# A change to a kernel

A Trainium2 kernel in Tile for eight cores. Each change is traced through the code before it is run; then its result is given, and at the end why.

## The reference

~~~python
import jax, jax.numpy as jnp
from jax import lax
import numpy as np
D_MODEL = 1024
BATCH = 1
SEQ = 512
DEPTH = 1
N_META = 16
D_RNN = 1024
N_RNN_HEADS = 4
RNN_HEAD_DIM = D_RNN // N_RNN_HEADS
RNN_CONV_WIDTH = 4
RG_LRU_C = 8.0
D_CONV = 1024
CONV_WIDTH = 31
D_FF = 2816
FFN_RESIDUAL_WEIGHT = 0.5
EPS = 1e-6
IN_SIZES = (D_RNN, D_RNN, D_CONV, D_CONV, D_MODEL, D_MODEL)
IN_TOTAL = sum(IN_SIZES)
IN_SPLITS = tuple(int(v) for v in np.cumsum(IN_SIZES)[:-1])
kernel_name = "hybrid_rglru_conformer_macaron"
def rmsnorm(x, g):
    xf = x.astype(jnp.float32)
    y = xf * lax.rsqrt(jnp.mean(xf * xf, axis=-1, keepdims=True) + EPS)
    return (y * g.astype(jnp.float32)).astype(x.dtype)
def layernorm(x, g, b):
    xf = x.astype(jnp.float32)
    mu = jnp.mean(xf, axis=-1, keepdims=True)
    var = jnp.mean(jnp.square(xf - mu), axis=-1, keepdims=True)
    y = (xf - mu) * lax.rsqrt(var + EPS)
    return (y * g.astype(jnp.float32) + b.astype(jnp.float32)).astype(x.dtype)
def swiglu_ffn(h, w_gu, w_down):
    gate, up = jnp.split(h @ w_gu, 2, axis=-1)
    return (jax.nn.silu(gate) * up) @ w_down
def causal_depthwise_conv(x, w, b):
    k_width, channels = w.shape
    out = lax.conv_general_dilated(
        x, w[:, None, :].astype(x.dtype), window_strides=(1,), padding=((k_width - 1, 0),),
        dimension_numbers=("NWC", "WIO", "NWC"), feature_group_count=channels)
    return out + b
def rg_lru(x, w_a, b_a, w_x, b_x, lam):
    bsz, t_len, _ = x.shape
    xb = x.reshape(bsz, t_len, N_RNN_HEADS, RNN_HEAD_DIM)
    r = jax.nn.sigmoid((jnp.einsum("bthi,hij->bthj", xb, w_a).reshape(bsz, t_len, D_RNN) + b_a).astype(jnp.float32))
    i = jax.nn.sigmoid((jnp.einsum("bthi,hij->bthj", xb, w_x).reshape(bsz, t_len, D_RNN) + b_x).astype(jnp.float32))
    log_a = -RG_LRU_C * r * jax.nn.softplus(-lam.astype(jnp.float32))
    a = jnp.exp(log_a)
    u = jnp.sqrt(-jnp.expm1(2.0 * log_a)) * (i * x.astype(jnp.float32))
    def combine(left, right):
        a_l, h_l = left
        a_r, h_r = right
        return a_l * a_r, a_r * h_l + h_r
    _, h = lax.associative_scan(combine, (a, u), axis=1)
    return h.astype(x.dtype)
def token_mixer(h, w_in, b_in, rnn_conv_w, rnn_conv_b, rg_w_a, rg_b_a, rg_w_x, rg_b_x, rg_lambda,
                rnn_w_proj, conv_dw_w, conv_dw_b, conv_ln_g, conv_ln_b, conv_w_proj, conv_b_proj, w_out):
    proj = h @ w_in + b_in
    x_rnn, y_rnn, glu_v, glu_g, gate_a, gate_b = jnp.split(proj, IN_SPLITS, axis=-1)
    xr = causal_depthwise_conv(x_rnn, rnn_conv_w, rnn_conv_b)
    xr = rg_lru(xr, rg_w_a, rg_b_a, rg_w_x, rg_b_x, rg_lambda)
    y_a = (xr * jax.nn.gelu(y_rnn)) @ rnn_w_proj
    v = glu_v * jax.nn.sigmoid(glu_g)
    v = causal_depthwise_conv(v, conv_dw_w, conv_dw_b)
    v = jax.nn.silu(layernorm(v, conv_ln_g, conv_ln_b))
    y_b = v @ conv_w_proj + conv_b_proj
    merged = jax.nn.sigmoid(gate_a) * y_a + jax.nn.sigmoid(gate_b) * y_b
    return merged @ w_out
def setup_float32(seed: int = 0) -> dict:
    key = jax.random.key(0)
    ks = iter(jax.random.split(key, 40))
    L = DEPTH
    f32 = jnp.float32
    def nrm(shape, fan_in):
        return jax.random.normal(next(ks), shape, f32) * (fan_in ** -0.5)
    def gain(shape):
        return 1.0 + 0.02 * jax.random.normal(next(ks), shape, f32)
    def bias(shape):
        return 0.01 * jax.random.normal(next(ks), shape, f32)
    x = jax.random.normal(next(ks), (BATCH, SEQ, D_MODEL), f32)
    meta_tokens = jax.random.normal(next(ks), (N_META, D_MODEL), f32)
    u = jax.random.uniform(next(ks), (L, D_RNN), f32, minval=0.9, maxval=0.999)
    s = u ** (1.0 / RG_LRU_C)
    rg_lambda = jnp.log(s) - jnp.log1p(-s)
    return {
        "x": x,
        "meta_tokens": meta_tokens,
        "ffn1_norm": gain((L, D_MODEL)),
        "ffn1_w_gu": nrm((L, D_MODEL, 2 * D_FF), D_MODEL),
        "ffn1_w_down": nrm((L, D_FF, D_MODEL), D_FF),
        "mix_norm": gain((L, D_MODEL)),
        "w_in": nrm((L, D_MODEL, IN_TOTAL), D_MODEL),
        "b_in": bias((L, IN_TOTAL)),
        "rnn_conv_w": nrm((L, RNN_CONV_WIDTH, D_RNN), RNN_CONV_WIDTH),
        "rnn_conv_b": bias((L, D_RNN)),
        "rg_w_a": nrm((L, N_RNN_HEADS, RNN_HEAD_DIM, RNN_HEAD_DIM), RNN_HEAD_DIM),
        "rg_b_a": bias((L, D_RNN)),
        "rg_w_x": nrm((L, N_RNN_HEADS, RNN_HEAD_DIM, RNN_HEAD_DIM), RNN_HEAD_DIM),
        "rg_b_x": bias((L, D_RNN)),
        "rg_lambda": rg_lambda,
        "rnn_w_proj": nrm((L, D_RNN, D_MODEL), D_RNN),
        "conv_dw_w": nrm((L, CONV_WIDTH, D_CONV), CONV_WIDTH),
        "conv_dw_b": bias((L, D_CONV)),
        "conv_ln_g": gain((L, D_CONV)),
        "conv_ln_b": bias((L, D_CONV)),
        "conv_w_proj": nrm((L, D_CONV, D_MODEL), D_CONV),
        "conv_b_proj": bias((L, D_MODEL)),
        "w_out": nrm((L, D_MODEL, D_MODEL), D_MODEL),
        "ffn2_norm": gain((L, D_MODEL)),
        "ffn2_w_gu": nrm((L, D_MODEL, 2 * D_FF), D_MODEL),
        "ffn2_w_down": nrm((L, D_FF, D_MODEL), D_FF),
        "final_norm": gain((D_MODEL,)),
    }
def reference_float32(x, meta_tokens, ffn1_norm, ffn1_w_gu, ffn1_w_down, mix_norm, w_in, b_in,
              rnn_conv_w, rnn_conv_b, rg_w_a, rg_b_a, rg_w_x, rg_b_x, rg_lambda, rnn_w_proj,
              conv_dw_w, conv_dw_b, conv_ln_g, conv_ln_b, conv_w_proj, conv_b_proj, w_out,
              ffn2_norm, ffn2_w_gu, ffn2_w_down, final_norm):
    bsz = x.shape[0]
    meta = jnp.broadcast_to(meta_tokens.astype(x.dtype)[None], (bsz, N_META, x.shape[-1]))
    h = jnp.concatenate([meta, x], axis=1)
    for l in range(DEPTH):
        h = h + FFN_RESIDUAL_WEIGHT * swiglu_ffn(rmsnorm(h, ffn1_norm[l]), ffn1_w_gu[l], ffn1_w_down[l])
        h = h + token_mixer(rmsnorm(h, mix_norm[l]), w_in[l], b_in[l], rnn_conv_w[l], rnn_conv_b[l],
                            rg_w_a[l], rg_b_a[l], rg_w_x[l], rg_b_x[l], rg_lambda[l], rnn_w_proj[l],
                            conv_dw_w[l], conv_dw_b[l], conv_ln_g[l], conv_ln_b[l], conv_w_proj[l],
                            conv_b_proj[l], w_out[l])
        h = h + FFN_RESIDUAL_WEIGHT * swiglu_ffn(rmsnorm(h, ffn2_norm[l]), ffn2_w_gu[l], ffn2_w_down[l])
    return rmsnorm(h, final_norm)[:, N_META:, :]
_drawn_inputs = setup_float32
def setup_float32(seed=0):
    import zlib
    import numpy as np
    out = dict(_drawn_inputs(seed))
    spreads = {}
    factors = {'ffn1_norm': 6.797,
     'mix_norm': 6.013,
     'b_in': 10.436,
     'rnn_conv_b': 13.279,
     'rg_b_a': 64.0,
     'rg_b_x': 53.579,
     'conv_dw_b': 64.0,
     'conv_ln_g': 64.0,
     'conv_ln_b': 200.0,
     'conv_b_proj': 200.0,
     'ffn2_norm': 22.102,
     'final_norm': 21.979}
    for name, (base, spread) in spreads.items():
        noise = np.random.default_rng([zlib.crc32(name.encode()), seed]).standard_normal(out[name].shape)
        drawn = base * np.exp(spread * noise) if base else spread * noise
        out[name] = __import__('jax').numpy.asarray(drawn.astype(out[name].dtype))
    for name, factor in factors.items():
        out[name] = (out[name] * factor).astype(out[name].dtype)
    return out
def setup_inputs():
    return {k: jnp.asarray(v).astype(jnp.bfloat16) for k, v in setup_float32(0).items()}
def reference(**inputs):
    out = reference_float32(**{k: v.astype(jnp.float32) for k, v in inputs.items()})
    return jax.tree.map(lambda v: v.astype(jnp.bfloat16), out)
~~~

## The kernel

This version passes the check below.

~~~python
import concourse.bass as bass
from concourse import mybir
BF = mybir.dt.bfloat16
F32 = mybir.dt.float32
I32 = mybir.dt.int32
A = mybir.AluOpType
F = mybir.ActivationFunctionType
ALL = ("core_a", "core_b", "hbm")
HEAD = ("core_a", "core_b")
G8 = [list(range(8))]
EPS = 1e-6
P = 128
NB = 33
TH = 8 * NB
FF = 352
MS = [(0, 128), (128, 128), (256, 96)]
(V_G1, V_GM, V_LG, V_LB, V_CBP, V_G2, V_GF) = (0, 8, 16, 24, 32, 40, 48)
V_BX, V_B = 56, 58
V_RCB, V_RCW, V_DWB, V_BA, V_BI, V_LAM, V_DW = 63, 65, 73, 74, 75, 76, 77
NV = 108
def input_shard_spec():
    return {
        "ffn1_w_down": (None, ALL, None),
        "ffn2_w_down": (None, ALL, None),
        "rnn_conv_w": (None, None, HEAD),
        "rnn_conv_b": (None, HEAD),
        "rg_w_a": (None, HEAD, None, "hbm"),
        "rg_w_x": (None, HEAD, None, "hbm"),
        "rg_b_a": (None, ALL),
        "rg_b_x": (None, ALL),
        "rg_lambda": (None, ALL),
        "conv_dw_w": (None, None, ALL),
        "conv_dw_b": (None, ALL),
    }
def kernel(tc, ins, outs):
    nc = tc.nc
    out = outs[0]
    spid = nc.sync.partition_id()
    apid = nc.scalar.partition_id()
    vpid = nc.vector.partition_id()
    with tc.sbuf_pool(name="w", bufs=1) as wp, tc.sbuf_pool(name="s", bufs=1) as sp, tc.sbuf_pool(
        name="t", bufs=2
    ) as tp, tc.sbuf_pool(name="b", bufs=2) as bp, tc.sbuf_pool(name="u", bufs=1) as up, tc.psum_pool(name="mm", bufs=5) as mmp, tc.psum_pool(name="sm", bufs=2) as smp, tc.psum_pool(
        name="st", bufs=1
    ) as stp:
        def mm_tile(name="mm", dt=F32, n=512):
            return mmp.tile([P, n], dt, name=name, tag="mm")
        x, meta = ins["x"], ins["meta_tokens"]
        xt = [[sp.tile([88, 1024], BF, name=f"x{h}{i}") for i in range(3)] for h in range(2)]
        rows = sp.tile([P, P], BF, name="rows")
        nc.gpsimd.memset(rows[:], 0.0)
        def load_x(h):
            for i in range(3):
                t0 = h * TH + i * 88 - 16
                if t0 < 0:
                    nc.sync.dma_start(out=xt[h][i][0:16, :], in_=meta[:, :])
                    nc.sync.dma_start(out=xt[h][i][16:88, :], in_=x[0, 0:72, :])
                else:
                    nc.sync.dma_start(out=xt[h][i][:], in_=x[0, t0 : t0 + 88, :])
        load_x(0)
        def vrow(r, src, n):
            nc.scalar.dma_start(out=rows[r : r + n, :], in_=src)
        def v8(name):
            a = ins[name]
            a = a[0, :] if len(a.shape) == 2 else a[:]
            return a.rearrange("(c p) -> c p", p=P)
        vrow(V_G1, v8("ffn1_norm"), 8)
        b_in = ins["b_in"][0, :]
        vrow(V_BX, b_in[bass.ds((apid // 2) * 256, 256)].rearrange("(c p) -> c p", p=P), 2)
        vrow(V_B, b_in.rearrange("(s n) -> s n", s=6)[1:6, bass.ds(apid * 128, 128)], 5)
        vrow(V_GM, v8("mix_norm"), 8)
        vrow(V_LG, v8("conv_ln_g"), 8)
        vrow(V_LB, v8("conv_ln_b"), 8)
        vrow(V_CBP, v8("conv_b_proj"), 8)
        vrow(V_G2, v8("ffn2_norm"), 8)
        vrow(V_GF, v8("final_norm"), 8)
        vrow(V_RCB, v8("rnn_conv_b"), 2)
        vrow(V_RCW, ins["rnn_conv_w"][0].rearrange("k (c p) -> (k c) p", p=P), 8)
        vrow(V_DWB, ins["conv_dw_b"][:, :], 1)
        vrow(V_BA, ins["rg_b_a"][:, :], 1)
        vrow(V_BI, ins["rg_b_x"][:, :], 1)
        vrow(V_LAM, ins["rg_lambda"][:, :], 1)
        vrow(V_DW, ins["conv_dw_w"][0], 31)
        def load_w(name, src, k, n, tag=None):
            t = wp.tile([P, k, n], BF, name=name, tag=tag or name)
            nc.sync.dma_start(out=t[:], in_=src.rearrange("(k p) n -> p k n", p=P))
            return t
        def load_ffn(pre):
            w = ins[pre + "_w_gu"][0]
            wg = load_w(pre + "g", w[:, bass.ds(spid * FF, FF)], 8, FF, "fg")
            wu = load_w(pre + "u", w[:, bass.ds(spid * FF + 2816, FF)], 8, FF, "fu")
            wd = wp.tile([P, 3, 1024], BF, name=pre + "d", tag="fd")
            def down():
                d = ins[pre + "_w_down"][0]
                nc.sync.dma_start(out=wd[:, 0:2, :], in_=d[0:256, :].rearrange("(k p) n -> p k n", p=P))
                nc.sync.dma_start(out=wd[0:96, 2, :], in_=d[256:352, :])
            return wg, wu, wd, down
        wg1, wu1, wd1, down1 = load_ffn("ffn1")
        load_x(1)
        down1()
        w_in = ins["w_in"][0]
        def wcol(name, s):
            return load_w(name, w_in[:, bass.ds(spid * 128 + s * 1024, 128)], 8, 128)
        win_g = wcol("win_g", 3)
        win_v = wcol("win_v", 2)
        win_x = load_w("win_x", w_in[:, bass.ds((spid // 2) * 256, 256)], 8, 256)
        rga = load_w("rga", ins["rg_w_a"][0, 0], 2, 128)
        rgx = load_w("rgx", ins["rg_w_x"][0, 0], 2, 128)
        win_y = wcol("win_y", 1)
        win_ga = wcol("win_ga", 4)
        win_gb = wcol("win_gb", 5)
        cbrow = wp.tile([1, 1024], BF, name="cbrow")
        nc.sync.dma_start(out=cbrow[:], in_=ins["conv_b_proj"][:, :])
        wpa = load_w("wpa", ins["rnn_w_proj"][0], 8, 1024)
        wpb = load_w("wpb", ins["conv_w_proj"][0], 8, 1024)
        wo = load_w("wo", ins["w_out"][0], 8, 1024)
        ones = wp.tile([P, P], BF, name="ones")
        nc.vector.memset(ones[:], 1.0)
        ident = wp.tile([P, P], BF, name="ident")
        nc.gpsimd.affine_select(
            ident[:], ones[:], pattern=[[-1, P]], compare_op=A.is_equal, fill=0.0, base=0, channel_multiplier=1
        )
        onesw = up.tile([88, 3, TH], BF, name="onesw")
        nc.vector.memset(onesw[:], 1.0)
        esel = up.tile([88, 3, TH], BF, name="esel")
        nc.gpsimd.affine_select(
            esel[:], onesw[:], pattern=[[88, 3], [-1, TH]], compare_op=A.is_equal, fill=0.0, base=0, channel_multiplier=1
        )
        sel = wp.tile([88, 3, NB], BF, name="sel")
        nc.vector.tensor_copy(sel[:], esel[:, :, bass.ds(vpid * NB, NB)])
        vps = mm_tile("vps", BF, 1024)
        nc.tensor.transpose(vps[:, 0:P], rows[:], ident[:])
        vec = wp.tile([P, P], F32, name="vec")
        nc.vector.tensor_copy(vec[:], vps[:, 0:P])
        def col(i):
            return vec[:, i : i + 1]
        def cb(i, n):
            return vec[:, i : i + 8].unsqueeze(2).broadcast_to([P, 8, n])
        def rsqrt(x_, shape, tag):
            p, n = shape
            xi = x_.bitcast(I32)
            yi = tp.tile([p, n], I32, name="rs_y", tag=tag + "y")
            xh = tp.tile([p, n], F32, name="rs_xh", tag=tag + "xh")
            t = tp.tile([p, n], F32, name="rs_t", tag=tag + "t")
            nc.vector.tensor_scalar(yi[:], xi, 1, None, op0=A.logical_shift_right)
            nc.vector.tensor_scalar(yi[:], yi[:], -1.0, 1597463007.0, op0=A.mult, op1=A.add)
            nc.vector.tensor_scalar(xh[:], x_, -0.5, None, op0=A.mult)
            y = yi[:].bitcast(F32)
            for _ in range(3):
                nc.vector.tensor_tensor(t[:], y, y, op=A.mult)
                nc.vector.tensor_tensor(t[:], t[:], xh[:], op=A.mult)
                nc.vector.scalar_tensor_tensor(out=y, in0=t[:], scalar=1.5, in1=y, op0=A.add, op1=A.mult)
            return y
        xn = [None, None]
        def prep(h):
            ssq = tp.tile([88, 3], F32, name="ssq")
            junk = up.tile([88, 1024], BF, name="junk")
            for i in range(3):
                nc.scalar.activation(junk[:], xt[h][i][:], F.Square, accum_out=ssq[:, i : i + 1])
            ms = tp.tile([88, 3], F32, name="ms")
            nc.vector.tensor_scalar(ms[:], ssq[:], 1.0 / 1024, EPS, op0=A.mult, op1=A.add)
            rstd = rsqrt(ms[:], (88, 3), "r0")
            xT = bp.tile([P, 8, TH], BF, name=f"xT{h}", tag="xT")
            for i in range(3):
                xs = tp.tile([88, 1024], BF, name="xs", tag="xs")
                nc.vector.tensor_scalar(xs[:], xt[h][i][:], rstd[:, i : i + 1], None, op0=A.mult)
                ps = mm_tile("tps", BF, 1024)
                for c in range(8):
                    nc.tensor.transpose(ps[:, c * 88 : (c + 1) * 88], xs[:, c * P : (c + 1) * P], ident[0:88, 0:88])
                nc.vector.tensor_tensor(
                    xT[:, :, i * 88 : (i + 1) * 88],
                    ps[:, 0 : 8 * 88].rearrange("p (c t) -> p c t", c=8),
                    cb(V_G1, 88),
                    op=A.mult,
                )
            xn[h] = xT
        def ffn(h, rhs, wg, wu, wd, tag):
            at = sp.tile([P, 3, TH], BF, name=f"at{tag}{h}")
            for m, (o, n) in enumerate(MS):
                pg = mm_tile("pg")
                pu = mm_tile("pu")
                for k in range(8):
                    nc.tensor.matmul(pg[0:n, 0:TH], wg[:, k, o : o + n], rhs(k), start=k == 0, stop=k == 7)
                sg = tp.tile([P, TH], BF, name="sg")
                nc.scalar.activation(sg[0:n, :], pg[0:n, 0:TH], F.Silu)
                for k in range(8):
                    nc.tensor.matmul(pu[0:n, 0:TH], wu[:, k, o : o + n], rhs(k), start=k == 0, stop=k == 7)
                nc.vector.tensor_tensor(at[0:n, m, :], pu[0:n, 0:TH], sg[0:n, :], op=A.mult)
            dst = bp.tile([P, 8, 8, NB], BF, name=f"dst{tag}{h}", tag="dst")
            for c in range(8):
                pd = mm_tile("pd")
                for m, (o, n) in enumerate(MS):
                    nc.tensor.matmul(
                        pd[:, 0:TH], wd[0:n, m, c * P : (c + 1) * P], at[0:n, m, :], start=m == 0, stop=m == 2
                    )
                src = pd[:, 0:TH].rearrange("p (s t) -> p s t", s=8)
                if c % 2 == 0:
                    nc.scalar.activation(dst[:, :, c, :], src, F.Copy, scale=0.5)
                else:
                    nc.vector.tensor_scalar(dst[:, :, c, :], src, 0.5, None, op0=A.mult)
            rcv = bp.tile([P, 8, TH], BF, name=f"rcv{tag}{h}", tag="rcv")
            a2a(rcv[:], dst[:].rearrange("p s c t -> p s (c t)"), h)
            return rcv
        def a2a(dst, src, h):
            with tc.collective(replica_groups=G8, shared_outs=[dst], sems=1, stream=f"s{h}") as cc:
                inc = cc.remote_dma_broadcast_einops(dst, src, remote_sem=cc.sems[0], rearrange="R p S f -> S p R f")
                cc.wait_inc(cc.sems[0], inc, acquire=[dst])
        def ag(dst, src, h, pat="R p f -> S p R f"):
            with tc.collective(replica_groups=G8, shared_outs=[dst], sems=1, stream=f"s{h}") as cc:
                inc = cc.remote_dma_broadcast_einops(dst, src, remote_sem=cc.sems[0], repeat=pat)
                cc.wait_inc(cc.sems[0], inc, acquire=[dst])
        def norm(ps, gi, name, h, res=True):
            sq = tp.tile([P, TH], BF, name="sq")
            nc.scalar.activation(sq[:], ps, F.Square)
            hg = tp.tile([P, 8, NB], F32, name="hg")
            nc.vector.tensor_tensor(hg[:], ps.rearrange("p (c t) -> p c t", c=8), cb(gi, NB), op=A.mult)
            st = stp.tile([P, 512], F32, name="st", tag="st")
            for c in range(8):
                nc.tensor.matmul(
                    st[:, 0:NB], ones[:], sq[:, c * NB : (c + 1) * NB], start=c == 0, stop=c == 7
                )
            ms = tp.tile([P, NB], F32, name="nms")
            nc.vector.tensor_scalar(ms[:], st[:, 0:NB], 1.0 / 1024, EPS, op0=A.mult, op1=A.add)
            y = rsqrt(ms[:], (P, NB), "rn")
            hn = sp.tile([P, TH], BF, name=f"{name}{h}")
            nc.vector.tensor_tensor(
                hn[:].rearrange("p (c t) -> p c t", c=8), hg[:], y.unsqueeze(1).broadcast_to([P, 8, NB]), op=A.mult
            )
            hr = None
            if res:
                hr = sp.tile([P, TH], BF, name=f"{name}r{h}")
                nc.scalar.copy(hr[:], ps)
            return hn, hr
        hres = [None, None]
        hall = [None, None]
        def post1(h, rcv):
            ps = smp.tile([P, 512], F32, name="sum", tag="sm")
            for r in range(8):
                nc.tensor.matmul(ps[:, 0:TH], ident[:], rcv[:, r, :], start=r == 0, stop=False)
            for c in range(8):
                for i in range(3):
                    nc.tensor.matmul(
                        ps[:, c * NB : (c + 1) * NB],
                        xt[h][i][:, c * P : (c + 1) * P],
                        sel[:, i, :],
                        start=False,
                        stop=c == 7 and i == 2,
                    )
            hn, hres[h] = norm(ps[:, 0:TH], V_GM, "h1", h)
            ha = bp.tile([P, 8, TH], BF, name=f"ha1{h}", tag="ha")
            ag(ha[:], hn[:], h)
            hall[h] = ha
        def rhs_of(ha):
            v = ha[:].rearrange("p r (c t) -> p r c t", c=8)
            return lambda k: v[:, :, k, :]
        vbuf = sp.tile([P, 30 + 2 * TH], BF, name="vbuf")
        xbuf = sp.tile([P, 2, 3 + 2 * TH], BF, name="xbuf")
        nc.gpsimd.memset(vbuf[:, 0:30], 0.0)
        nc.gpsimd.memset(xbuf[:, :, 0:3], 0.0)
        hs = sp.tile([P, 2 * TH], F32, name="hs")
        dconv = wp.tile([P, 31, P], BF, name="dconv")
        dcx = wp.tile([P, 8, P], BF, name="dcx")
        sc4 = wp.tile([P, 8], F32, name="sc4")
        def consts2():
            for k in range(8):
                nc.vector.tensor_scalar(dcx[:, k, :], ident[:], col(V_RCW + k), None, op0=A.mult)
            for k in range(31):
                nc.vector.tensor_scalar(dconv[:, k, :], ident[:], col(V_DW + k), None, op0=A.mult)
            l = col(V_LAM)
            nc.scalar.activation(sc4[:, 4:5], l, F.Abs)
            nc.scalar.activation(sc4[:, 4:5], sc4[:, 4:5], F.Exp, scale=-1.0)
            nc.scalar.activation(sc4[:, 4:5], sc4[:, 4:5], F.Ln, bias=1.0)
            nc.vector.tensor_scalar(sc4[:, 5:6], l, -1.0, 0.0, op0=A.mult, op1=A.max)
            nc.vector.tensor_tensor(sc4[:, 6:7], sc4[:, 4:5], sc4[:, 5:6], op=A.add)
            nc.vector.tensor_scalar(sc4[:, 0:1], sc4[:, 6:7], 4.0, None, op0=A.mult)
            nc.vector.tensor_scalar(sc4[:, 1:2], sc4[:, 6:7], -4.0, None, op0=A.mult)
            nc.vector.tensor_scalar(sc4[:, 2:3], col(V_BA), 0.5, None, op0=A.mult)
            nc.vector.tensor_scalar(sc4[:, 3:4], col(V_BI), 0.5, None, op0=A.mult)
        hb = wp.tile([P, 8], F32, name="hb")
        def consts3():
            nc.vector.tensor_scalar(hb[:, 0:5], vec[:, V_B : V_B + 5], 0.5, None, op0=A.mult)
        def proj(h, w, cols, rhs):
            ps = mm_tile("win")
            for k in range(8):
                nc.tensor.matmul(
                    ps[:, 0:TH].rearrange("p (r t) -> p r t", r=8), w[:, k, cols], rhs(k), start=k == 0, stop=k == 7
                )
            return ps[:, 0:TH]
        full = slice(0, 128)
        rcv2 = [None, None]
        def sig_from_tanh(dst, t):
            nc.vector.tensor_scalar(dst, t, 0.5, 0.5, op0=A.mult, op1=A.add)
        def mixer(h):
            rhs = rhs_of(hall[h])
            o = h * TH
            dst = sp.tile([P, 8, 4, NB], BF, name=f"dm{h}")
            pg = proj(h, win_g, full, rhs)
            tg = tp.tile([P, TH], BF, name="tg")
            nc.scalar.activation(tg[:], pg, F.Tanh, scale=0.5, bias=hb[:, 2:3])
            sig_from_tanh(tg[:], tg[:])
            pv = proj(h, win_v, full, rhs)
            nc.vector.scalar_tensor_tensor(
                out=vbuf[:, 30 + o : 30 + o + TH], in0=pv, scalar=col(V_B + 1), in1=tg[:], op0=A.add, op1=A.mult
            )
            for j in range(2):
                px = proj(h, win_x, slice(j * 128, j * 128 + 128), rhs)
                nc.scalar.activation(xbuf[:, j, 3 + o : 3 + o + TH], px, F.Identity, bias=col(V_BX + j))
            pc = mm_tile("pc")
            for k in range(31):
                nc.tensor.matmul(pc[:, 0:TH], dconv[:, k, :], vbuf[:, o + k : o + k + TH], start=k == 0, stop=k == 30)
            nc.vector.tensor_scalar(
                dst[:, :, 0, :], pc[:, 0:TH].rearrange("p (s t) -> p s t", s=8), col(V_DWB), None, op0=A.add
            )
            xr = tp.tile([P, 2, TH], BF, name="xr")
            for j in range(2):
                px = mm_tile("pxc")
                for k in range(4):
                    nc.tensor.matmul(
                        px[:, 0:TH], dcx[:, 2 * k + j, :], xbuf[:, j, o + k : o + k + TH], start=k == 0, stop=k == 3
                    )
                nc.vector.tensor_scalar(xr[:, j, :], px[:, 0:TH], col(V_RCB + j), None, op0=A.add)
            pr = mm_tile("pr")
            pi = mm_tile("pi")
            for j in range(2):
                nc.tensor.matmul(pr[:, 0:TH], rga[:, j, :], xr[:, j, :], start=j == 0, stop=j == 1)
            for j in range(2):
                nc.tensor.matmul(pi[:, 0:TH], rgx[:, j, :], xr[:, j, :], start=j == 0, stop=j == 1)
            tr = up.tile([P, TH], F32, name="tr")
            nc.scalar.activation(tr[:], pr[:, 0:TH], F.Tanh, scale=0.5, bias=sc4[:, 2:3])
            ti = up.tile([P, TH], F32, name="ti")
            nc.scalar.activation(ti[:], pi[:, 0:TH], F.Tanh, scale=0.5, bias=sc4[:, 3:4])
            th = up.tile([P, TH], F32, name="th")
            nc.scalar.activation(th[:], tr[:], F.Tanh, scale=sc4[:, 0:1], bias=sc4[:, 0:1])
            aa = up.tile([P, TH], F32, name="aa")
            nc.scalar.activation(aa[:], tr[:], F.Exp, scale=sc4[:, 1:2], bias=sc4[:, 1:2])
            a2 = up.tile([P, TH], F32, name="a2")
            nc.scalar.activation(a2[:], aa[:], F.Square)
            nc.vector.scalar_tensor_tensor(out=a2[:], in0=a2[:], scalar=1.0, in1=th[:], op0=A.add, op1=A.mult)
            nc.scalar.activation(a2[:], a2[:], F.Sqrt, scale=0.25)
            ix = up.tile([P, TH], F32, name="ix")
            nc.vector.scalar_tensor_tensor(
                out=ix[:],
                in0=ti[:],
                scalar=1.0,
                in1=xr[:].rearrange("p j t -> p (j t)")[:, bass.ds((vpid % 2) * TH, TH)],
                op0=A.add,
                op1=A.mult,
            )
            nc.vector.tensor_tensor(ix[:], ix[:], a2[:], op=A.mult)
            nc.vector.tensor_tensor_scan(
                out=hs[:, o : o + TH],
                data0=aa[:],
                data1=ix[:],
                initial=0.0 if h == 0 else hs[:, o - 1 : o],
                op0=A.mult,
                op1=A.add,
            )
            py = proj(h, win_y, full, rhs)
            yg = up.tile([P, TH], F32, name="yg")
            nc.scalar.activation(yg[:], py, F.Gelu_apprx_tanh, bias=col(V_B + 0))
            nc.vector.tensor_tensor(
                dst[:, :, 1, :],
                hs[:, o : o + TH].rearrange("p (s t) -> p s t", s=8),
                yg[:].rearrange("p (s t) -> p s t", s=8),
                op=A.mult,
            )
            for q, w in ((0, win_ga), (1, win_gb)):
                pga = proj(h, w, full, rhs)
                tt = tp.tile([P, TH], BF, name="tt")
                nc.scalar.activation(tt[:], pga, F.Tanh, scale=0.5, bias=hb[:, 3 + q : 4 + q])
                sig_from_tanh(dst[:, :, 2 + q, :], tt[:].rearrange("p (s t) -> p s t", s=8))
            r2 = sp.tile([P, 8, 4 * NB], BF, name=f"r2{h}")
            a2a(r2[:], dst[:].rearrange("p s q t -> p s (q t)"), h)
            rcv2[h] = r2
        onesrow = wp.tile([1, NB], BF, name="onesrow")
        nc.vector.memset(onesrow[:], 1.0)
        def tail(h):
            r2 = rcv2[h][:].rearrange("p r (q t) -> p r q t", q=4)
            cv, za, ga, gb = (r2[:, :, q, :] for q in range(4))
            st = stp.tile([P, 512], F32, name="st", tag="st")
            for c in range(8):
                nc.tensor.matmul(st[:, 0:NB], ones[:], cv[:, c, :], start=c == 0, stop=c == 7)
            mean = tp.tile([P, NB], F32, name="mean")
            nc.vector.tensor_scalar(mean[:], st[:, 0:NB], 1.0 / 1024, None, op0=A.mult)
            cen = up.tile([P, 8, NB], F32, name="cen")
            nc.vector.tensor_tensor(cen[:], cv, mean[:].unsqueeze(1).broadcast_to([P, 8, NB]), op=A.subtract)
            sq = tp.tile([P, TH], BF, name="sq2")
            nc.scalar.activation(sq[:], cen[:].rearrange("p c t -> p (c t)"), F.Square)
            st2 = stp.tile([P, 512], F32, name="st2", tag="st")
            for c in range(8):
                nc.tensor.matmul(
                    st2[:, 0:NB], ones[:], sq[:, c * NB : (c + 1) * NB], start=c == 0, stop=c == 7
                )
            nc.vector.tensor_tensor(cen[:], cen[:], cb(V_LG, NB), op=A.mult)
            ms = tp.tile([P, NB], F32, name="lms")
            nc.vector.tensor_scalar(ms[:], st2[:, 0:NB], 1.0 / 1024, EPS, op0=A.mult, op1=A.add)
            y = rsqrt(ms[:], (P, NB), "rl")
            nc.vector.tensor_tensor(cen[:], cen[:], y.unsqueeze(1).broadcast_to([P, 8, NB]), op=A.mult)
            nc.vector.tensor_tensor(cen[:], cen[:], cb(V_LB, NB), op=A.add)
            zb = tp.tile([P, 8, NB], BF, name="zb")
            nc.scalar.activation(zb[:], cen[:], F.Silu)
            pa = smp.tile([P, 512], F32, name="pa", tag="sm")
            for c in range(8):
                for r in range(8):
                    nc.tensor.matmul(
                        pa[:, c * NB : (c + 1) * NB],
                        wpa[:, r, c * P : (c + 1) * P],
                        za[:, r, :],
                        start=r == 0,
                        stop=r == 7,
                    )
            pb = smp.tile([P, 512], F32, name="pb", tag="sm")
            for c in range(8):
                nc.tensor.matmul(
                    pb[:, c * NB : (c + 1) * NB], cbrow[:, c * P : (c + 1) * P], onesrow[:], start=True, stop=False
                )
                for r in range(8):
                    nc.tensor.matmul(
                        pb[:, c * NB : (c + 1) * NB],
                        wpb[:, r, c * P : (c + 1) * P],
                        zb[:, r, :],
                        start=False,
                        stop=r == 7,
                    )
            m1 = up.tile([P, 8, NB], F32, name="m1")
            nc.vector.tensor_tensor(m1[:], pa[:, 0:TH].rearrange("p (c t) -> p c t", c=8), ga, op=A.mult)
            m2 = up.tile([P, 8, NB], F32, name="m2")
            nc.vector.tensor_tensor(m2[:], pb[:, 0:TH].rearrange("p (c t) -> p c t", c=8), gb, op=A.mult)
            mg = tp.tile([P, 8, NB], BF, name="mg")
            nc.vector.tensor_tensor(mg[:], m1[:], m2[:], op=A.add)
            po = smp.tile([P, 512], F32, name="po", tag="sm")
            nc.tensor.matmul(po[:, 0:TH], ident[:], hres[h][:], start=True, stop=False)
            for c in range(8):
                for r in range(8):
                    nc.tensor.matmul(
                        po[:, c * NB : (c + 1) * NB],
                        wo[:, r, c * P : (c + 1) * P],
                        mg[:, r, :],
                        start=False,
                        stop=c == 7 and r == 7,
                    )
            hn, hres[h] = norm(po[:, 0:TH], V_G2, "h2", h)
            ha = bp.tile([P, 8, TH], BF, name=f"ha2{h}", tag="ha")
            ag(ha[:], hn[:], h)
            hall[h] = ha
        def final(h, rcv):
            ps = smp.tile([P, 512], F32, name="fsum", tag="sm")
            nc.tensor.matmul(ps[:, 0:TH], ident[:], hres[h][:], start=True, stop=False)
            for r in range(8):
                nc.tensor.matmul(ps[:, 0:TH], ident[:], rcv[:, r, :], start=False, stop=r == 7)
            hn, _ = norm(ps[:, 0:TH], V_GF, "h3", h, res=False)
            ha = bp.tile([P, 8, 8, NB], BF, name=f"ha3{h}", tag="ha")
            ag(ha[:], hn[:].rearrange("p (c t) -> p c t", c=8), h, "R p c t -> S p c R t")
            hv = ha[:].rearrange("p c r t -> p c (r t)")
            for i in range(3):
                n = 88
                pt = mm_tile("ptr", BF, 1024)
                for c in range(8):
                    nc.tensor.transpose(pt[0:n, c * P : (c + 1) * P], hv[:, c, i * n : (i + 1) * n], ident[:])
                o = tp.tile([P, 1024], BF, name="o", tag="xs")
                nc.vector.tensor_copy(o[0:n, 0:512], pt[0:n, 0:512])
                nc.scalar.copy(o[0:n, 512:1024], pt[0:n, 512:1024])
                t0 = h * TH + i * n - 16
                lo = max(0, -t0)
                nc.sync.dma_start(out=out[0, t0 + lo : t0 + n, :], in_=o[lo:n, :])
        prep(0)
        prep(1)
        rc = [None, None]
        for h in range(2):
            rc[h] = ffn(h, lambda k, h=h: xn[h][:, k, :], wg1, wu1, wd1, "a")
            if h == 0:
                consts3()
                consts2()
        wg2, wu2, wd2, down2 = load_ffn("ffn2")
        down2()
        for h in range(2):
            post1(h, rc[h])
            mixer(h)
        for h in range(2):
            tail(h)
            rc[h] = ffn(h, lambda k, f=rhs_of(hall[h]): f(k), wg2, wu2, wd2, "b")
        for h in range(2):
            final(h, rc[h])
~~~

## The check

Each version is built for the chip and then run in the instruction-level simulator with its race detector on. The run must end, and the outputs must be finite and agree with the reference within bounds. A version can fail by a data race, a semaphore race, a deadlock, NaN or inf, wrong values, a read of memory that it has not written, or a refusal by the build. The simulator fills memory that was never written with NaN and refuses most reads of bytes that still belong to an earlier tile. Tile gives a tile its slot at its first write; tiles of one tag take their slots in the order in which the code first writes them, while other ready work may be reordered; a deadlock over slots is found when the kernel is built.

## Change 1, to the kernel above

~~~diff
--- before.py
+++ after.py
@@ -14,10 +14,10 @@
 TH = 8 * NB
 FF = 352
 MS = [(0, 128), (128, 128), (256, 96)]
-(V_G1, V_GM, V_LG, V_LB, V_CBP, V_G2, V_GF) = (0, 8, 16, 24, 32, 40, 48)
-V_BX, V_B = 56, 58
-V_RCB, V_RCW, V_DWB, V_BA, V_BI, V_LAM, V_DW = 63, 65, 73, 74, 75, 76, 77
-NV = 108
+(V_GM, V_LG, V_LB, V_G2, V_GF) = (0, 8, 16, 24, 32)
+V_BX, V_B = 48, 50
+V_RCB, V_RCW, V_DWB, V_BA, V_BI, V_DW = 55, 57, 65, 66, 67, 68
+NV = 99
 def input_shard_spec():
     return {
         "ffn1_w_down": (None, ALL, None),
@@ -36,7 +36,7 @@
     nc = tc.nc
     out = outs[0]
     spid = nc.sync.partition_id()
-    apid = nc.scalar.partition_id()
+    gpid = nc.gpsimd.partition_id()
     vpid = nc.vector.partition_id()
     with tc.sbuf_pool(name="w", bufs=1) as wp, tc.sbuf_pool(name="s", bufs=1) as sp, tc.sbuf_pool(
         name="t", bufs=2
@@ -46,64 +46,75 @@
         def mm_tile(name="mm", dt=F32, n=512):
             return mmp.tile([P, n], dt, name=name, tag="mm")
         x, meta = ins["x"], ins["meta_tokens"]
-        xt = [[sp.tile([88, 1024], BF, name=f"x{h}{i}") for i in range(3)] for h in range(2)]
+        xall = [sp.tile([88, 3, 1024], BF, name=f"x{h}") for h in range(2)]
+        xt = [[xall[h][:, i, :] for i in range(3)] for h in range(2)]
         rows = sp.tile([P, P], BF, name="rows")
-        nc.gpsimd.memset(rows[:], 0.0)
-        def load_x(h):
-            for i in range(3):
-                t0 = h * TH + i * 88 - 16
-                if t0 < 0:
-                    nc.sync.dma_start(out=xt[h][i][0:16, :], in_=meta[:, :])
-                    nc.sync.dma_start(out=xt[h][i][16:88, :], in_=x[0, 0:72, :])
-                else:
-                    nc.sync.dma_start(out=xt[h][i][:], in_=x[0, t0 : t0 + 88, :])
-        load_x(0)
-        def vrow(r, src, n):
-            nc.scalar.dma_start(out=rows[r : r + n, :], in_=src)
+        rows1 = sp.tile([8, P], BF, name="rows1")
+        lamc = wp.tile([P, 1], BF, name="lamc")
         def v8(name):
             a = ins[name]
             a = a[0, :] if len(a.shape) == 2 else a[:]
             return a.rearrange("(c p) -> c p", p=P)
-        vrow(V_G1, v8("ffn1_norm"), 8)
+        nc.sync.dma_start(out=xall[0][16:88, 0, :], in_=x[0, 0:72, :])
+        nc.scalar.dma_start(out=xall[0][0:16, 0, :], in_=meta[:, :])
+        nc.sync.dma_start(out=xall[0][:, 1, :], in_=x[0, 72:160, :])
+        nc.scalar.dma_start(out=rows1[:], in_=v8("ffn1_norm"))
+        nc.sync.dma_start(out=xall[0][:, 2, :], in_=x[0, 160:248, :])
+        nc.scalar.dma_start(out=lamc[:], in_=ins["rg_lambda"].rearrange("o p -> p o"))
+        def vrow(r, src, n):
+            nc.gpsimd.dma_start(out=rows[r : r + n, :], in_=src)
         b_in = ins["b_in"][0, :]
-        vrow(V_BX, b_in[bass.ds((apid // 2) * 256, 256)].rearrange("(c p) -> c p", p=P), 2)
-        vrow(V_B, b_in.rearrange("(s n) -> s n", s=6)[1:6, bass.ds(apid * 128, 128)], 5)
         vrow(V_GM, v8("mix_norm"), 8)
-        vrow(V_LG, v8("conv_ln_g"), 8)
-        vrow(V_LB, v8("conv_ln_b"), 8)
-        vrow(V_CBP, v8("conv_b_proj"), 8)
-        vrow(V_G2, v8("ffn2_norm"), 8)
-        vrow(V_GF, v8("final_norm"), 8)
+        vrow(V_BX, b_in[bass.ds((gpid // 2) * 256, 256)].rearrange("(c p) -> c p", p=P), 2)
+        vrow(V_B, b_in.rearrange("(s n) -> s n", s=6)[1:6, bass.ds(gpid * 128, 128)], 5)
         vrow(V_RCB, v8("rnn_conv_b"), 2)
         vrow(V_RCW, ins["rnn_conv_w"][0].rearrange("k (c p) -> (k c) p", p=P), 8)
         vrow(V_DWB, ins["conv_dw_b"][:, :], 1)
         vrow(V_BA, ins["rg_b_a"][:, :], 1)
         vrow(V_BI, ins["rg_b_x"][:, :], 1)
-        vrow(V_LAM, ins["rg_lambda"][:, :], 1)
         vrow(V_DW, ins["conv_dw_w"][0], 31)
-        def load_w(name, src, k, n, tag=None):
+        vrow(V_LG, v8("conv_ln_g"), 8)
+        vrow(V_LB, v8("conv_ln_b"), 8)
+        vrow(V_G2, v8("ffn2_norm"), 8)
+        vrow(V_GF, v8("final_norm"), 8)
+        recent = []
+        def paced(inst, n):
+            if n and len(recent) >= n:
+                tc.add_manual_dep(
+                    inst.ins,
+                    recent[-n].ins.name,
+                    mybir.DependencyInfo(mybir.DependencyClass.Sync, mybir.DependencyReason.DATA),
+                    reason="pace",
+                )
+            recent.append(inst)
+        def load_w(name, src, k, n, tag=None, parts=1, pace=0):
             t = wp.tile([P, k, n], BF, name=name, tag=tag or name)
-            nc.sync.dma_start(out=t[:], in_=src.rearrange("(k p) n -> p k n", p=P))
+            v = src.rearrange("(k p) n -> p k n", p=P)
+            kk = k // parts
+            for q in range(parts):
+                d = nc.sync.dma_start(out=t[:, q * kk : (q + 1) * kk, :], in_=v[:, q * kk : (q + 1) * kk, :])
+                paced(d, pace)
             return t
-        def load_ffn(pre):
+        def load_ffn(pre, parts=1, pace=0):
             w = ins[pre + "_w_gu"][0]
-            wg = load_w(pre + "g", w[:, bass.ds(spid * FF, FF)], 8, FF, "fg")
-            wu = load_w(pre + "u", w[:, bass.ds(spid * FF + 2816, FF)], 8, FF, "fu")
+            wg = load_w(pre + "g", w[:, bass.ds(spid * FF, FF)], 8, FF, "fg", parts, pace)
+            wu = load_w(pre + "u", w[:, bass.ds(spid * FF + 2816, FF)], 8, FF, "fu", parts, pace)
             wd = wp.tile([P, 3, 1024], BF, name=pre + "d", tag="fd")
             def down():
                 d = ins[pre + "_w_down"][0]
-                nc.sync.dma_start(out=wd[:, 0:2, :], in_=d[0:256, :].rearrange("(k p) n -> p k n", p=P))
-                nc.sync.dma_start(out=wd[0:96, 2, :], in_=d[256:352, :])
+                for q in range(3):
+                    n = (128, 128, 96)[q]
+                    paced(nc.sync.dma_start(out=wd[0:n, q, :], in_=d[128 * q : 128 * q + n, :]), pace)
             return wg, wu, wd, down
-        wg1, wu1, wd1, down1 = load_ffn("ffn1")
-        load_x(1)
+        wg1, wu1, wd1, down1 = load_ffn("ffn1", 2)
+        nc.sync.dma_start(out=xall[1][:], in_=x[0, 248:512, :].rearrange("(i p) d -> p i d", p=88))
         down1()
         w_in = ins["w_in"][0]
         def wcol(name, s):
             return load_w(name, w_in[:, bass.ds(spid * 128 + s * 1024, 128)], 8, 128)
+        win_x = load_w("win_x", w_in[:, bass.ds((spid // 2) * 256, 256)], 8, 256)
         win_g = wcol("win_g", 3)
         win_v = wcol("win_v", 2)
-        win_x = load_w("win_x", w_in[:, bass.ds((spid // 2) * 256, 256)], 8, 256)
         rga = load_w("rga", ins["rg_w_a"][0, 0], 2, 128)
         rgx = load_w("rgx", ins["rg_w_x"][0, 0], 2, 128)
         win_y = wcol("win_y", 1)
@@ -111,9 +122,9 @@
         win_gb = wcol("win_gb", 5)
         cbrow = wp.tile([1, 1024], BF, name="cbrow")
         nc.sync.dma_start(out=cbrow[:], in_=ins["conv_b_proj"][:, :])
-        wpa = load_w("wpa", ins["rnn_w_proj"][0], 8, 1024)
-        wpb = load_w("wpb", ins["conv_w_proj"][0], 8, 1024)
-        wo = load_w("wo", ins["w_out"][0], 8, 1024)
+        wpb = load_w("wpb", ins["conv_w_proj"][0], 8, 1024, None, 8, 3)
+        wpa = load_w("wpa", ins["rnn_w_proj"][0], 8, 1024, None, 8, 3)
+        wo = load_w("wo", ins["w_out"][0], 8, 1024, None, 8, 3)
         ones = wp.tile([P, P], BF, name="ones")
         nc.vector.memset(ones[:], 1.0)
         ident = wp.tile([P, P], BF, name="ident")
@@ -128,13 +139,28 @@
         )
         sel = wp.tile([88, 3, NB], BF, name="sel")
         nc.vector.tensor_copy(sel[:], esel[:, :, bass.ds(vpid * NB, NB)])
-        vps = mm_tile("vps", BF, 1024)
-        nc.tensor.transpose(vps[:, 0:P], rows[:], ident[:])
-        vec = wp.tile([P, P], F32, name="vec")
-        nc.vector.tensor_copy(vec[:], vps[:, 0:P])
+        sc4 = wp.tile([P, 8], F32, name="sc4")
+        nc.scalar.preload_act_table_set("natural_log_exp_and_others")
+        nc.scalar.activation(sc4[:, 4:5], lamc[:], F.Abs)
+        nc.scalar.activation(sc4[:, 4:5], sc4[:, 4:5], F.Exp, scale=-1.0)
+        nc.scalar.activation(sc4[:, 4:5], sc4[:, 4:5], F.Ln, bias=1.0)
+        nc.vector.tensor_scalar(sc4[:, 5:6], lamc[:], -1.0, 0.0, op0=A.mult, op1=A.max)
+        nc.vector.tensor_tensor(sc4[:, 6:7], sc4[:, 4:5], sc4[:, 5:6], op=A.add)
+        nc.vector.tensor_scalar(sc4[:, 0:1], sc4[:, 6:7], 4.0, None, op0=A.mult)
+        nc.vector.tensor_scalar(sc4[:, 1:2], sc4[:, 6:7], -4.0, None, op0=A.mult)
+        nc.scalar.preload_act_table(F.Silu)
+        v1ps = mm_tile("v1ps", BF, 1024)
+        nc.tensor.transpose(v1ps[:, 0:8], rows1[:], ident[0:8, 0:8])
+        vec1 = wp.tile([P, 8], F32, name="vec1")
+        nc.vector.tensor_copy(vec1[:], v1ps[:, 0:8])
+        vec = wp.tile([P, NV], F32, name="vec")
+        def load_vec():
+            vps = mm_tile("vps", BF, 1024)
+            nc.tensor.transpose(vps[:, 0:NV], rows[0:NV, :], ident[0:NV, 0:NV])
+            nc.vector.tensor_copy(vec[:], vps[:, 0:NV])
         def col(i):
             return vec[:, i : i + 1]
-        def cb(i, n):
+        def cb(i, n, vec=vec):
             return vec[:, i : i + 8].unsqueeze(2).broadcast_to([P, 8, n])
         def rsqrt(x_, shape, tag):
             p, n = shape
@@ -146,7 +172,7 @@
             nc.vector.tensor_scalar(yi[:], yi[:], -1.0, 1597463007.0, op0=A.mult, op1=A.add)
             nc.vector.tensor_scalar(xh[:], x_, -0.5, None, op0=A.mult)
             y = yi[:].bitcast(F32)
-            for _ in range(3):
+            for _ in range(2):
                 nc.vector.tensor_tensor(t[:], y, y, op=A.mult)
                 nc.vector.tensor_tensor(t[:], t[:], xh[:], op=A.mult)
                 nc.vector.scalar_tensor_tensor(out=y, in0=t[:], scalar=1.5, in1=y, op0=A.add, op1=A.mult)
@@ -155,22 +181,34 @@
         def prep(h):
             ssq = tp.tile([88, 3], F32, name="ssq")
             junk = up.tile([88, 1024], BF, name="junk")
+            junkv = up.tile([88, 1024], BF, name="junkv")
             for i in range(3):
-                nc.scalar.activation(junk[:], xt[h][i][:], F.Square, accum_out=ssq[:, i : i + 1])
+                if i == 1:
+                    nc.vector.scalar_tensor_tensor(
+                        out=junkv[:],
+                        in0=xt[h][i],
+                        scalar=1.0,
+                        in1=xt[h][i],
+                        op0=A.mult,
+                        op1=A.mult,
+                        accum_out=ssq[:, i : i + 1],
+                    )
+                else:
+                    nc.scalar.activation(junk[:], xt[h][i], F.Square, accum_out=ssq[:, i : i + 1])
             ms = tp.tile([88, 3], F32, name="ms")
             nc.vector.tensor_scalar(ms[:], ssq[:], 1.0 / 1024, EPS, op0=A.mult, op1=A.add)
             rstd = rsqrt(ms[:], (88, 3), "r0")
             xT = bp.tile([P, 8, TH], BF, name=f"xT{h}", tag="xT")
             for i in range(3):
                 xs = tp.tile([88, 1024], BF, name="xs", tag="xs")
-                nc.vector.tensor_scalar(xs[:], xt[h][i][:], rstd[:, i : i + 1], None, op0=A.mult)
+                nc.vector.tensor_scalar(xs[:], xt[h][i], rstd[:, i : i + 1], None, op0=A.mult)
                 ps = mm_tile("tps", BF, 1024)
                 for c in range(8):
                     nc.tensor.transpose(ps[:, c * 88 : (c + 1) * 88], xs[:, c * P : (c + 1) * P], ident[0:88, 0:88])
                 nc.vector.tensor_tensor(
                     xT[:, :, i * 88 : (i + 1) * 88],
                     ps[:, 0 : 8 * 88].rearrange("p (c t) -> p c t", c=8),
-                    cb(V_G1, 88),
+                    cb(0, 88, vec1),
                     op=A.mult,
                 )
             xn[h] = xT
@@ -258,22 +296,21 @@
         nc.gpsimd.memset(vbuf[:, 0:30], 0.0)
         nc.gpsimd.memset(xbuf[:, :, 0:3], 0.0)
         hs = sp.tile([P, 2 * TH], F32, name="hs")
-        dconv = wp.tile([P, 31, P], BF, name="dconv")
+        id32 = wp.tile([P, 32], BF, name="id32")
+        dc = wp.tile([P, 31, 32], BF, name="dc")
         dcx = wp.tile([P, 8, P], BF, name="dcx")
-        sc4 = wp.tile([P, 8], F32, name="sc4")
         def consts2():
+            nc.gpsimd.tensor_tensor(id32[:], ident[:, 0:32], ident[:, 32:64], op=A.add)
+            nc.gpsimd.tensor_tensor(id32[:], id32[:], ident[:, 64:96], op=A.add)
+            nc.gpsimd.tensor_tensor(id32[:], id32[:], ident[:, 96:128], op=A.add)
             for k in range(8):
-                nc.vector.tensor_scalar(dcx[:, k, :], ident[:], col(V_RCW + k), None, op0=A.mult)
-            for k in range(31):
-                nc.vector.tensor_scalar(dconv[:, k, :], ident[:], col(V_DW + k), None, op0=A.mult)
-            l = col(V_LAM)
-            nc.scalar.activation(sc4[:, 4:5], l, F.Abs)
-            nc.scalar.activation(sc4[:, 4:5], sc4[:, 4:5], F.Exp, scale=-1.0)
-            nc.scalar.activation(sc4[:, 4:5], sc4[:, 4:5], F.Ln, bias=1.0)
-            nc.vector.tensor_scalar(sc4[:, 5:6], l, -1.0, 0.0, op0=A.mult, op1=A.max)
-            nc.vector.tensor_tensor(sc4[:, 6:7], sc4[:, 4:5], sc4[:, 5:6], op=A.add)
-            nc.vector.tensor_scalar(sc4[:, 0:1], sc4[:, 6:7], 4.0, None, op0=A.mult)
-            nc.vector.tensor_scalar(sc4[:, 1:2], sc4[:, 6:7], -4.0, None, op0=A.mult)
+                nc.gpsimd.tensor_scalar(dcx[:, k, :], ident[:], col(V_RCW + k), None, op0=A.mult)
+            nc.vector.tensor_tensor(
+                dc[:],
+                id32[:].unsqueeze(1).broadcast_to([P, 31, 32]),
+                vec[:, V_DW : V_DW + 31].unsqueeze(2).broadcast_to([P, 31, 32]),
+                op=A.mult,
+            )
             nc.vector.tensor_scalar(sc4[:, 2:3], col(V_BA), 0.5, None, op0=A.mult)
             nc.vector.tensor_scalar(sc4[:, 3:4], col(V_BI), 0.5, None, op0=A.mult)
         hb = wp.tile([P, 8], F32, name="hb")
@@ -293,23 +330,18 @@
         def mixer(h):
             rhs = rhs_of(hall[h])
             o = h * TH
-            dst = sp.tile([P, 8, 4, NB], BF, name=f"dm{h}")
+            dst = sp.tile([P, 8, 3, NB], BF, name=f"dm{h}")
+            dcv = sp.tile([P, 8, NB], BF, name=f"dcv{h}")
+            for j in range(2):
+                px = proj(h, win_x, slice(j * 128, j * 128 + 128), rhs)
+                nc.scalar.activation(xbuf[:, j, 3 + o : 3 + o + TH], px, F.Identity, bias=col(V_BX + j))
             pg = proj(h, win_g, full, rhs)
-            tg = tp.tile([P, TH], BF, name="tg")
+            tg = tp.tile([P, TH], F32, name="tg")
             nc.scalar.activation(tg[:], pg, F.Tanh, scale=0.5, bias=hb[:, 2:3])
             sig_from_tanh(tg[:], tg[:])
             pv = proj(h, win_v, full, rhs)
             nc.vector.scalar_tensor_tensor(
                 out=vbuf[:, 30 + o : 30 + o + TH], in0=pv, scalar=col(V_B + 1), in1=tg[:], op0=A.add, op1=A.mult
-            )
-            for j in range(2):
-                px = proj(h, win_x, slice(j * 128, j * 128 + 128), rhs)
-                nc.scalar.activation(xbuf[:, j, 3 + o : 3 + o + TH], px, F.Identity, bias=col(V_BX + j))
-            pc = mm_tile("pc")
-            for k in range(31):
-                nc.tensor.matmul(pc[:, 0:TH], dconv[:, k, :], vbuf[:, o + k : o + k + TH], start=k == 0, stop=k == 30)
-            nc.vector.tensor_scalar(
-                dst[:, :, 0, :], pc[:, 0:TH].rearrange("p (s t) -> p s t", s=8), col(V_DWB), None, op0=A.add
             )
             xr = tp.tile([P, 2, TH], BF, name="xr")
             for j in range(2):
@@ -355,11 +387,39 @@
                 op0=A.mult,
                 op1=A.add,
             )
+            pcs = [mm_tile(f"pc{i}") for i in range(4)]
+            for k in range(31):
+                j = k % 4
+                for i in range(4):
+                    nc.tensor.matmul(
+                        pcs[i][32 * j : 32 * j + 32, 0:TH],
+                        dc[32 * i : 32 * i + 32, k, :],
+                        vbuf[32 * i : 32 * i + 32, o + k : o + k + TH],
+                        start=k < 4,
+                        stop=k + 4 > 30,
+                        tile_position=(32 * i, 32 * j),
+                    )
+            ev = tp.tile([P, 4, TH], BF, name="ev")
+            for i in range(4):
+                if i % 2:
+                    nc.vector.tensor_copy(ev[:, i, :], pcs[i][:, 0:TH])
+                else:
+                    nc.scalar.copy(ev[:, i, :], pcs[i][:, 0:TH])
+            pcv = mm_tile("pcv")
+            for i in range(4):
+                nc.tensor.matmul(
+                    pcv[32 * i : 32 * i + 32, 0:TH], id32[:], ev[:, i, :], start=True, stop=True, tile_position=(0, 32 * i)
+                )
+            nc.vector.tensor_scalar(
+                dcv[:], pcv[:, 0:TH].rearrange("p (s t) -> p s t", s=8), col(V_DWB), None, op0=A.add
+            )
+            r2c = sp.tile([P, 8, NB], BF, name=f"r2c{h}")
+            a2a(r2c[:], dcv[:], h)
             py = proj(h, win_y, full, rhs)
             yg = up.tile([P, TH], F32, name="yg")
             nc.scalar.activation(yg[:], py, F.Gelu_apprx_tanh, bias=col(V_B + 0))
             nc.vector.tensor_tensor(
-                dst[:, :, 1, :],
+                dst[:, :, 0, :],
                 hs[:, o : o + TH].rearrange("p (s t) -> p s t", s=8),
                 yg[:].rearrange("p (s t) -> p s t", s=8),
                 op=A.mult,
@@ -368,15 +428,16 @@
                 pga = proj(h, w, full, rhs)
                 tt = tp.tile([P, TH], BF, name="tt")
                 nc.scalar.activation(tt[:], pga, F.Tanh, scale=0.5, bias=hb[:, 3 + q : 4 + q])
-                sig_from_tanh(dst[:, :, 2 + q, :], tt[:].rearrange("p (s t) -> p s t", s=8))
-            r2 = sp.tile([P, 8, 4 * NB], BF, name=f"r2{h}")
+                sig_from_tanh(dst[:, :, 1 + q, :], tt[:].rearrange("p (s t) -> p s t", s=8))
+            r2 = sp.tile([P, 8, 3 * NB], BF, name=f"r2{h}")
             a2a(r2[:], dst[:].rearrange("p s q t -> p s (q t)"), h)
-            rcv2[h] = r2
+            rcv2[h] = (r2, r2c)
         onesrow = wp.tile([1, NB], BF, name="onesrow")
         nc.vector.memset(onesrow[:], 1.0)
         def tail(h):
-            r2 = rcv2[h][:].rearrange("p r (q t) -> p r q t", q=4)
-            cv, za, ga, gb = (r2[:, :, q, :] for q in range(4))
+            r2 = rcv2[h][0][:].rearrange("p r (q t) -> p r q t", q=3)
+            za, ga, gb = (r2[:, :, q, :] for q in range(3))
+            cv = rcv2[h][1]
             st = stp.tile([P, 512], F32, name="st", tag="st")
             for c in range(8):
                 nc.tensor.matmul(st[:, 0:NB], ones[:], cv[:, c, :], start=c == 0, stop=c == 7)
@@ -469,9 +530,10 @@
         for h in range(2):
             rc[h] = ffn(h, lambda k, h=h: xn[h][:, k, :], wg1, wu1, wd1, "a")
             if h == 0:
+                load_vec()
                 consts3()
                 consts2()
-        wg2, wu2, wd2, down2 = load_ffn("ffn2")
+        wg2, wu2, wd2, down2 = load_ffn("ffn2", 4, 3)
         down2()
         for h in range(2):
             post1(h, rc[h])
~~~

### Trace

**Step 1. The diff, hunk by hunk.**
- Constants: the row map of `rows` is renumbered. `V_G1`, `V_CBP` and `V_LAM` go, and `NV` becomes 99.
- Load hunk: `xt` becomes views of two `[88, 3, 1024]` tiles. `rows1` and `lamc` are new. `nc.gpsimd.memset(rows[:], 0.0)` goes. The `vrow` DMAs move to the gpsimd queue, with `gpid`.
- Weights: loads are split in parts, with `paced` edges between DMAs. `win_x` and `wpb` move earlier.
- `sc4` is filled early from `lamc`. `v1ps`/`vec1` carry `ffn1_norm`. `load_vec()` transposes `rows[0:NV, :]`.
- `rsqrt`: two Newton rounds in place of three.
- `prep`: the middle square sum moves to the vector engine, with `junkv`.
- `consts2`: `id32`, `dc` and `dcx`, partly on gpsimd.
- `mixer`: the 31-tap convolution is tiled into `pcs` (four mm slots), then `ev`, then `pcv`. There is a separate `a2a` for `dcv`, `dst` has three fields, and `tg` is F32.
- `tail` takes `cv` from the new tile. The main sequence calls `load_vec()` before `consts3()`.

**Step 2. Row map of `rows`.**
Is every row that the transpose reads written? The writers, by constant:
- `V_GM` 0: rows 0–7. `V_LG` 8: rows 8–15. `V_LB` 16: rows 16–23. `V_G2` 24: rows 24–31. `V_GF` 32: rows 32–39.
- `V_BX` 48, n=2: rows 48–49. `V_B` 50, n=5: rows 50–54. `V_RCB` 55, n=2: rows 55–56. `V_RCW` 57, n=8: rows 57–64.
- `V_DWB` 65, `V_BA` 66, `V_BI` 67: one row each. `V_DW` 68, n=31: rows 68–98.

The last row is 98, so `NV = 99` agrees. Between 39 and 48 nothing is written: rows 40–47 have no `vrow`. Two eight-row vectors left the first group (56 − 16 = 40), but `V_BX` moved down only eight.

In the earlier code the full-tile memset covered rows 108–127, which no vector filled. The diff removes that memset, and no other line writes `rows`.

**Step 3. The read of those rows.**
`nc.tensor.transpose(vps[:, 0:NV], rows[0:NV, :], ident[0:NV, 0:NV])` takes partitions 0 through 98 as its operand, so partitions 40–47, 256 bytes each, are read unwritten. The tile is in pool `s` under its own name with `bufs=1`, so it is first-use memory holding the NaN fill.

Does the result matter? If the transpose passes data through, columns 40–47 of `vec` become NaN. `cb(V_GF, NB)` ends at column 39 and `col(V_BX)` starts at 48, so no later reader names 40–47. If it multiplies by the identity, NaN times zero spoils every column. The Trainium skill's tensor-engine page describes the transpose as a matmul in transpose mode with identity as an operand, and does not settle NaN there. Either way `nc.tensor.copy`-style selection plays no part: the instruction itself reads never-written bytes, and `nc.vector.tensor_copy(vec[:], vps[:, 0:NV])` reads the result. This occurs on every core and schedule.

Correction: no `nc.tensor.copy` exists in the code; the point rests on the transpose and the vector copy alone.

**Step 4. Early vectors.**
`rows1` has eight rows, all written by the `ffn1_norm` DMA, and `v1ps[:, 0:8]` is read only there. `lamc` is `[128, 1]`, written by one DMA before `F.Abs`. `sc4` columns 4, 5, 6, 0 and 1 are written in order; 2 and 3 follow in `consts2`, before `mixer`. `load_vec()` comes before `consts3()`, so `vec` has a writer before each reader.

**Step 5. x loads.**
Half 0: 16 meta rows, then x 0–71, 72–159, 160–247. Half 1: 248–511 is 264 rows, cut as 3 × 88. Token t0 for h=1, i=0 is 264 − 16 = 248. This agrees.

**Step 6. Pacing.**
For `wpb`, part 0 waits on the third DMA back, always one issued earlier on the same sync queue. Edges point backwards only. The ffn2 `wg` also waits for the release of `fg`, whose readers are ffn1 matmuls that depend on earlier loads. No cycle appears.

**Step 7. Tiled convolution.**
For k=0, j=0: `pcs[0..3]` partitions 0–31, start. For k=3, j=3: partitions 96–127, start. For k=4, j=0 accumulates. For k=30, j=2, stop; k=27, 28, 29 stop j=3, 0, 1.

Could a start clear a neighbour's bits? The PSUM page limits the clear to the bank and the quadrants written, and each quadrant has its own start. Could two row tiles collide in a bank? Row tile i writes only `pcs[i]`, its own bank, which is the separation required.

Slots: `pc0`–`pc3` take four of five, and `pcv` is the fifth. `pr` and `pi` are released by the `tr` and `ti` activations, which need nothing from `pcs`. The `ev` copies free `pcs`, so slots advance.

Arithmetic: `id32[p, m]` is 1 where p mod 32 = m, so `dc[32i+m, k, m]` holds channel 32i+m's tap. `id32` applied to `ev[:, i, :]` adds the four quadrants into channel 32i+m. The bf16 rounding of partials is of the order of `dcv`'s own rounding.

**Step 8. Operands and precision.**
gpsimd reads only SBUF here (`ident`, `id32`, `vec`). The vector square sum has F32 `accum_out`. Two Newton rounds take about 3.4% through 0.2% to about 5e-6, below bf16.

**Step 9. Collectives and `tail`.**
Two a2a calls follow each other on stream `s{h}` with distinct destinations. The internals of `tc.collective` are not printed, so nothing is concluded there. `cv` is passed as a tile without `[:]` to `tensor_tensor`; how the builder treats it is not shown.

**Step 10. Space.**
Pools w, s, t, b and u come to about 89,440 + 38,592 + 24,384 + 33,792 + 17,856 = 204,064 bytes, under about 212,800.

**Step 11. Weighing.**
The one certain fault is the gap at rows 40–47, with the memset gone. It is met at `load_vec()`, after the first half of ffn1. The forecast is a read of never-written memory. A report as NaN is the nearest alternative, and a pass is possible only if the NaN columns stay isolated and unchecked.

Verdict before the run: it reads memory that it has not written, or goes out of bounds (chance of passing: 10 in 100).

### Result

The version produced NaN or inf.

~~~text
concourse.bass_interp.WorkerFailure: Worker process crashed during simulation: 1 (exit code 1), 2 (exit code 1), 3 (exit code 1), 4 (exit code 1), 5 (exit code 1), 6 (exit code 1), 7 (exit code 1), 8 (exit code 1)
Worker 1 raised bass_rust.NonfiniteError: vps_465 has 1024 nan elements, 8.080808080808081%
(The other workers' errors are in this exception's `raised`, and on stderr.)
~~~

## Trying a fix

Steps 2 and 3 found this fault. The 1024 NaN elements of `vps_465` are 8 columns by 128 partitions, and 1024 of 128 × 99 is 8.0808%: the unwritten rows 40–47. The later constants must start at 40, which makes `NV` 91.

~~~diff
--- before.py
+++ after.py
@@ -16,7 +16,7 @@
 MS = [(0, 128), (128, 128), (256, 96)]
 (V_GM, V_LG, V_LB, V_G2, V_GF) = (0, 8, 16, 24, 32)
-V_BX, V_B = 48, 50
-V_RCB, V_RCW, V_DWB, V_BA, V_BI, V_DW = 55, 57, 65, 66, 67, 68
-NV = 99
+V_BX, V_B = 40, 42
+V_RCB, V_RCW, V_DWB, V_BA, V_BI, V_DW = 47, 49, 57, 58, 59, 60
+NV = 91
 def input_shard_spec():
     return {
~~~

The rows become 40–41, 42–46, 47–48, 49–56, 57, 58, 59 and 60–90, so all 91 transposed rows are written without overlap. Every reader of `vec` uses these constants. The operand stays an odd count, as 99 was, and `vec` shrinks. The remaining risk lies in what the first fault hid: the tiled convolution, the second `a2a` on a stream, and precision. A pass is likely. Chance of passing: 86 in 100.

The patched version passed the check.

The run confirms that with no unwritten row left the version passes in the simulator; the patched version was not run on a chip. The patch cures the fault and gives up no overlap and no part of the change. The try's "must start at 40" is too strong: restoring `nc.gpsimd.memset(rows[:], 0.0)` would also give every transposed row a value, at the cost of an order before the row DMAs.

## Why change 1 failed

The rule starts from the check's text: memory that was never written holds NaN, so each row that the transpose reads needs a writer if the vector copy reads that row's column of `vps`, whether or not that column of `vec` is used later. Before the change the full-tile memset of `rows` gave the rows that no vector fills a value.

The version was not run on a chip, so the run does not show whether NaN bits left in those rows would stay in their own columns there.

The trace in hindsight. Step 2 decided it: "rows 40–47 have no `vrow`", together with the removed memset. Steps 3 and 11 carried it to the transpose, the instruction whose output the message names. The forecast named the unwritten read and gave a NaN report as its nearest alternative; NaN is how the check reported it.

The result settles step 3's doubt for the simulator: its transpose kept the NaN in eight columns and did not spread them over all 99.

Step 9 rested on unprinted collective internals and on `cv` passed without `[:]`; the patched version keeps both and passes in the simulator. The slip about `nc.tensor.copy` was corrected inside step 3. Step 6's "third DMA back" is loose: `recent` does not record the `cbrow` DMA, so for `wpb` part 0 `recent[-3]` is the `win_y` load, the fourth DMA back in the code; the edge still points backwards.

To carry over. When a change renumbers a packed row map and drops the memset behind it, list each writer's first row and length, and check that they cover every row the transpose reads, gaps in the middle included.
